# FFN down projection: seven-product block scheme for the four-tile parts of the hidden dimension

A Trainium2 kernel in Tile, reviewed for correctness before it was run.

## The reference

~~~python
import math
import jax, jax.numpy as jnp
from jax import lax
import numpy as np
D_MODEL = 1024
BATCH = 1
SEQ = 512
DEPTH = 1
ATTN_HEADS = 8
ATTN_QK_DIM = 32
ATTN_V_DIM = 2 * ATTN_QK_DIM
ATTN_WIDTH = ATTN_HEADS * ATTN_V_DIM
Q_BLOCK = 128
SSM_HEADS = 16
SSM_HEAD_DIM = 64
SSM_WIDTH = SSM_HEADS * SSM_HEAD_DIM
SSM_GROUPS = 2
SSM_HEADS_PER_GROUP = SSM_HEADS // SSM_GROUPS
SSM_STATE = 128
CONV_WIDTH = 4
CHUNK = 128
MIX_WIDTH = ATTN_WIDTH + SSM_WIDTH
D_FF = 2816
EPS = 1e-6
Q_COLS = ATTN_HEADS * 2 * ATTN_QK_DIM
K_COLS = ATTN_HEADS * 2 * ATTN_QK_DIM
V_COLS = ATTN_WIDTH
Z_COLS = SSM_WIDTH
XBC_COLS = SSM_WIDTH + 2 * SSM_GROUPS * SSM_STATE
DT_COLS = SSM_HEADS
IN_COLS = Q_COLS + K_COLS + V_COLS + Z_COLS + XBC_COLS + DT_COLS
IN_SPLITS = (Q_COLS, Q_COLS + K_COLS, Q_COLS + K_COLS + V_COLS,
             Q_COLS + K_COLS + V_COLS + Z_COLS,
             Q_COLS + K_COLS + V_COLS + Z_COLS + XBC_COLS)
kernel_name = 'hymba_diffattn_ssd_macaron_layer'
def rms_norm(x, g):
    xf = x.astype(jnp.float32)
    y = xf * lax.rsqrt(jnp.mean(xf * xf, axis=-1, keepdims=True) + EPS)
    return (y * g.astype(jnp.float32)).astype(x.dtype)
def swiglu(h, w_gate, w_up, w_down):
    return (jax.nn.silu(h @ w_gate) * (h @ w_up)) @ w_down
def alibi_slopes(n):
    return jnp.asarray(2.0 ** (-8.0 * np.arange(1, n + 1) / n), dtype=jnp.float32)
def diff_attention(q, k, v, lam, subln_g, lambda_init):
    b, s, _ = q.shape
    f32 = jnp.float32
    q = q.astype(f32).reshape(b, s, ATTN_HEADS, 2, ATTN_QK_DIM) * (ATTN_QK_DIM ** -0.5)
    k = k.astype(f32).reshape(b, s, ATTN_HEADS, 2, ATTN_QK_DIM)
    v = v.astype(f32).reshape(b, s, ATTN_HEADS, ATTN_V_DIM).transpose(0, 2, 1, 3)
    q1, q2 = q[..., 0, :].transpose(0, 2, 1, 3), q[..., 1, :].transpose(0, 2, 1, 3)
    k1, k2 = k[..., 0, :].transpose(0, 2, 1, 3), k[..., 1, :].transpose(0, 2, 1, 3)
    slopes = alibi_slopes(ATTN_HEADS)
    kpos = jnp.arange(s)
    nb = s // Q_BLOCK
    def to_blocks(t):
        return t.reshape(b, ATTN_HEADS, nb, Q_BLOCK, ATTN_QK_DIM).transpose(2, 0, 1, 3, 4)
    def block(args):
        q1b, q2b, start = args
        qpos = start + jnp.arange(Q_BLOCK)
        dist = qpos[:, None] - kpos[None, :]
        causal = dist >= 0
        bias = -slopes[:, None, None] * dist.astype(f32)
        def probs(qb, kk):
            sc = jnp.einsum('bhqd,bhkd->bhqk', qb, kk) + bias
            return jax.nn.softmax(jnp.where(causal, sc, -jnp.inf), axis=-1)
        a = probs(q1b, k1) - lam * probs(q2b, k2)
        return jnp.einsum('bhqk,bhkv->bhqv', a, v)
    starts = jnp.arange(nb) * Q_BLOCK
    o = lax.map(block, (to_blocks(q1), to_blocks(q2), starts))
    o = o.transpose(1, 0, 3, 2, 4).reshape(b, s, ATTN_HEADS, ATTN_V_DIM)
    o = rms_norm(o, subln_g) * (1.0 - lambda_init)
    return o.reshape(b, s, ATTN_WIDTH)
def causal_depthwise_conv(u, w, bias):
    c = u.shape[-1]
    out = lax.conv_general_dilated(u, w[:, None, :], window_strides=(1,),
                                   padding=[(CONV_WIDTH - 1, 0)],
                                   dimension_numbers=('NWC', 'WIO', 'NWC'),
                                   feature_group_count=c)
    return out + bias
def segsum(a):
    t = a.shape[-1]
    rep = jnp.broadcast_to(a[..., :, None], a.shape + (t,))
    rep = jnp.where(jnp.tril(jnp.ones((t, t), dtype=bool), -1), rep, 0.0)
    ss = jnp.cumsum(rep, axis=-2)
    return jnp.where(jnp.tril(jnp.ones((t, t), dtype=bool)), ss, -jnp.inf)
def ssd_chunked(x, a, bm, cm):
    b, s = x.shape[:2]
    c = s // CHUNK
    x = x.reshape(b, c, CHUNK, SSM_GROUPS, SSM_HEADS_PER_GROUP, SSM_HEAD_DIM)
    a = a.reshape(b, c, CHUNK, SSM_GROUPS, SSM_HEADS_PER_GROUP).transpose(0, 3, 4, 1, 2)
    bm = bm.reshape(b, c, CHUNK, SSM_GROUPS, SSM_STATE)
    cm = cm.reshape(b, c, CHUNK, SSM_GROUPS, SSM_STATE)
    a_cs = jnp.cumsum(a, axis=-1)
    decay = jnp.exp(segsum(a))
    cb = jnp.einsum('bclgn,bcsgn->bgcls', cm, bm)
    y_diag = jnp.einsum('bgjcls,bcsgjp->bclgjp', cb[:, :, None] * decay, x)
    decay_states = jnp.exp(a_cs[..., -1:] - a_cs)
    states = jnp.einsum('bclgn,bgjcl,bclgjp->bcgjpn', bm, decay_states, x)
    states = jnp.concatenate([jnp.zeros_like(states[:, :1]), states], axis=1)
    decay_chunk = jnp.exp(segsum(jnp.pad(a_cs[..., -1], ((0, 0), (0, 0), (0, 0), (1, 0)))))
    states = jnp.einsum('bgjzc,bcgjpn->bzgjpn', decay_chunk, states)[:, :-1]
    y_off = jnp.einsum('bclgn,bcgjpn,bgjcl->bclgjp', cm, states, jnp.exp(a_cs))
    return (y_diag + y_off).reshape(b, s, SSM_GROUPS, SSM_HEADS_PER_GROUP, SSM_HEAD_DIM)
def ssd_mixer(z, xbc, dt, conv_w, conv_b, dt_bias, a_log, d_skip, norm_g):
    b, s, _ = z.shape
    f32 = jnp.float32
    xbc = jax.nn.silu(causal_depthwise_conv(xbc, conv_w, conv_b))
    xs, bm, cm = jnp.split(xbc, [SSM_WIDTH, SSM_WIDTH + SSM_GROUPS * SSM_STATE], axis=-1)
    xs = xs.astype(f32).reshape(b, s, SSM_GROUPS, SSM_HEADS_PER_GROUP, SSM_HEAD_DIM)
    bm = bm.astype(f32).reshape(b, s, SSM_GROUPS, SSM_STATE)
    cm = cm.astype(f32).reshape(b, s, SSM_GROUPS, SSM_STATE)
    dt = jax.nn.softplus(dt.astype(f32) + dt_bias.astype(f32)).reshape(b, s, SSM_GROUPS, SSM_HEADS_PER_GROUP)
    a = -jnp.exp(a_log.astype(f32)).reshape(SSM_GROUPS, SSM_HEADS_PER_GROUP)
    y = ssd_chunked(xs * dt[..., None], a * dt, bm, cm)
    y = y + xs * d_skip.astype(f32).reshape(SSM_GROUPS, SSM_HEADS_PER_GROUP, 1)
    y = y.reshape(b, s, SSM_WIDTH) * jax.nn.silu(z.astype(f32))
    y = rms_norm(y.reshape(b, s, SSM_GROUPS, SSM_WIDTH // SSM_GROUPS),
                 norm_g.reshape(SSM_GROUPS, SSM_WIDTH // SSM_GROUPS))
    return y.reshape(b, s, SSM_WIDTH).astype(z.dtype)
def hybrid_layer(x, ffn1_pre_g, ffn1_w_gate, ffn1_w_up, ffn1_w_down, ffn1_post_g,
                 mix_pre_g, w_in, lambda_q1, lambda_k1, lambda_q2, lambda_k2, attn_subln_g,
                 conv_w, conv_b, dt_bias, a_log, d_skip, ssm_norm_g, w_out, mix_post_g,
                 ffn2_pre_g, ffn2_w_gate, ffn2_w_up, ffn2_w_down, ffn2_post_g, lambda_init):
    h = rms_norm(x, ffn1_pre_g)
    x = x + 0.5 * rms_norm(swiglu(h, ffn1_w_gate, ffn1_w_up, ffn1_w_down), ffn1_post_g)
    h = rms_norm(x, mix_pre_g)
    proj = h @ w_in
    q, k, v, z, xbc, dt = jnp.split(proj, IN_SPLITS, axis=-1)
    f32 = jnp.float32
    lam = (jnp.exp(jnp.sum(lambda_q1.astype(f32) * lambda_k1.astype(f32)))
           - jnp.exp(jnp.sum(lambda_q2.astype(f32) * lambda_k2.astype(f32))) + lambda_init)
    attn = diff_attention(q, k, v, lam, attn_subln_g, lambda_init).astype(x.dtype)
    ssm = ssd_mixer(z, xbc, dt, conv_w, conv_b, dt_bias, a_log, d_skip, ssm_norm_g)
    mixed = jnp.concatenate([attn, ssm], axis=-1) @ w_out
    x = x + rms_norm(mixed, mix_post_g)
    h = rms_norm(x, ffn2_pre_g)
    x = x + 0.5 * rms_norm(swiglu(h, ffn2_w_gate, ffn2_w_up, ffn2_w_down), ffn2_post_g)
    return x
def setup_inputs(seed: int = 0) -> dict:
    key = jax.random.key(seed)
    ks = jax.random.split(key, 28)
    f32 = jnp.float32
    def normal(k, shape, scale):
        return jax.random.normal(k, shape, f32) * scale
    def gain(k, shape):
        return 1.0 + 0.05 * jax.random.normal(k, shape, f32)
    L = DEPTH
    u = jax.random.uniform(ks[15], (L, SSM_HEADS), f32)
    dt0 = jnp.exp(u * (math.log(0.1) - math.log(0.001)) + math.log(0.001))
    dt_bias = dt0 + jnp.log(-jnp.expm1(-dt0))
    return {
        'x': normal(ks[0], (BATCH, SEQ, D_MODEL), 1.0),
        'ffn1_pre_g': gain(ks[1], (L, D_MODEL)),
        'ffn1_w_gate': normal(ks[2], (L, D_MODEL, D_FF), D_MODEL ** -0.5),
        'ffn1_w_up': normal(ks[3], (L, D_MODEL, D_FF), D_MODEL ** -0.5),
        'ffn1_w_down': normal(ks[4], (L, D_FF, D_MODEL), D_FF ** -0.5),
        'ffn1_post_g': gain(ks[5], (L, D_MODEL)),
        'mix_pre_g': gain(ks[6], (L, D_MODEL)),
        'w_in': normal(ks[7], (L, D_MODEL, IN_COLS), D_MODEL ** -0.5),
        'lambda_q1': normal(ks[8], (L, ATTN_QK_DIM), 0.1),
        'lambda_k1': normal(ks[9], (L, ATTN_QK_DIM), 0.1),
        'lambda_q2': normal(ks[10], (L, ATTN_QK_DIM), 0.1),
        'lambda_k2': normal(ks[11], (L, ATTN_QK_DIM), 0.1),
        'attn_subln_g': gain(ks[12], (L, ATTN_V_DIM)),
        'conv_w': normal(ks[13], (L, CONV_WIDTH, XBC_COLS), CONV_WIDTH ** -0.5),
        'conv_b': normal(ks[14], (L, XBC_COLS), 0.02),
        'dt_bias': dt_bias,
        'a_log': jnp.log(jax.random.uniform(ks[16], (L, SSM_HEADS), f32, 1.0, 16.0)),
        'd_skip': 1.0 + 0.1 * jax.random.normal(ks[17], (L, SSM_HEADS), f32),
        'ssm_norm_g': gain(ks[18], (L, SSM_WIDTH)),
        'w_out': normal(ks[19], (L, MIX_WIDTH, D_MODEL), MIX_WIDTH ** -0.5),
        'mix_post_g': gain(ks[20], (L, D_MODEL)),
        'ffn2_pre_g': gain(ks[21], (L, D_MODEL)),
        'ffn2_w_gate': normal(ks[22], (L, D_MODEL, D_FF), D_MODEL ** -0.5),
        'ffn2_w_up': normal(ks[23], (L, D_MODEL, D_FF), D_MODEL ** -0.5),
        'ffn2_w_down': normal(ks[24], (L, D_FF, D_MODEL), D_FF ** -0.5),
        'ffn2_post_g': gain(ks[25], (L, D_MODEL)),
    }
def reference(x, ffn1_pre_g, ffn1_w_gate, ffn1_w_up, ffn1_w_down, ffn1_post_g,
              mix_pre_g, w_in, lambda_q1, lambda_k1, lambda_q2, lambda_k2, attn_subln_g,
              conv_w, conv_b, dt_bias, a_log, d_skip, ssm_norm_g, w_out, mix_post_g,
              ffn2_pre_g, ffn2_w_gate, ffn2_w_up, ffn2_w_down, ffn2_post_g):
    for i in range(DEPTH):
        lambda_init = 0.8 - 0.6 * math.exp(-0.3 * i)
        x = hybrid_layer(x, ffn1_pre_g[i], ffn1_w_gate[i], ffn1_w_up[i], ffn1_w_down[i], ffn1_post_g[i],
                         mix_pre_g[i], w_in[i], lambda_q1[i], lambda_k1[i], lambda_q2[i], lambda_k2[i],
                         attn_subln_g[i], conv_w[i], conv_b[i], dt_bias[i], a_log[i], d_skip[i],
                         ssm_norm_g[i], w_out[i], mix_post_g[i],
                         ffn2_pre_g[i], ffn2_w_gate[i], ffn2_w_up[i], ffn2_w_down[i], ffn2_post_g[i],
                         lambda_init)
    return x
_drawn_inputs = setup_inputs
def setup_inputs(seed=0):
    import zlib
    import numpy as np
    out = dict(_drawn_inputs(seed))
    spreads = {}
    factors = {'lambda_q1': 4.219,
     'lambda_k1': 8.0,
     'lambda_k2': 3.18,
     'attn_subln_g': 3.612,
     'conv_b': 3.25,
     'ffn2_post_g': 3.545,
     'ssm_norm_g': 3.011}
    for name, (base, spread) in spreads.items():
        noise = np.random.default_rng([zlib.crc32(name.encode()), seed]).standard_normal(out[name].shape)
        drawn = base * np.exp(spread * noise) if base else spread * noise
        out[name] = __import__('jax').numpy.asarray(drawn.astype(out[name].dtype))
    for name, factor in factors.items():
        out[name] = (out[name] * factor).astype(out[name].dtype)
    return out
~~~

## The kernel before

This version passed the check below.

~~~python
from contextlib import nullcontext
import concourse.bass as bass
from concourse import mybir
from concourse.masks import make_identity
F32 = mybir.dt.float32
F32R = mybir.dt.float32r
AF = mybir.ActivationFunctionType
ALU = mybir.AluOpType
AX = mybir.AxisListType
PSUM = bass.MemoryType.PSUM
P = 128
D = 1024
S = 512
NT = S // P
KT = D // P
DFF = 2816
EPS = 1e-6
LAMBDA_INIT = 0.2
Q0, K0, V0, Z0, X0, B0, C0, DT0 = 0, 512, 1024, 1536, 2560, 3584, 3840, 4096
NEG = -1.0e38
class Layer:
    def __init__(s, tc, pool, psum, dram):
        s.tc, s.nc, s.pool, s.psum, s.dram = tc, tc.nc, pool, psum, dram
        s.n = 0
        s.fg, s.lag = [], 0
    def t(s, shape, dt, tag, bufs=1):
        s.n += 1
        return s.pool.tile(shape, dt, tag=tag, name=f"{tag}_{s.n}", bufs=bufs)
    def blk(s, shape, dt=F32):
        return s.t(shape, dt, "blk", 12)
    def k4(s, shape, dt=F32, tag="ka"):
        return s.t(shape, dt, tag, {"ka": 3, "kb": 3, "kc": 2, "bc": 2}[tag])
    def m(s, shape=(P, S), dt=F32, tag="m"):
        return s.t(list(shape), dt, tag, {"m": 2, "at": 2, "cv": 2, "dd": 1}[tag])
    def sm(s, n, bufs=2, tag=None, dt=F32):
        return s.t([P, n], dt, tag or f"sm{n}", bufs)
    def pa(s):
        s.n += 1
        return s.psum.tile([P, S], F32, tag="pa", name=f"pa_{s.n}", bufs=3)
    def pb(s):
        s.n += 1
        return s.psum.tile([P, S], F32, tag="pb", name=f"pb_{s.n}", bufs=2)
    def po(s):
        s.n += 1
        return s.psum.tile([P, S], F32, tag="po", name=f"po_{s.n}", bufs=1)
    def pt(s):
        s.n += 1
        return s.psum.tile([P, S], F32, tag="pt", name=f"pt_{s.n}", bufs=2)
    def consts(s):
        nc = s.nc
        s.ident = s.t([P, P], F32, "ident")
        make_identity(nc, s.ident)
        s.mhalf = s.t([P, 32], F32, "mhalf")[:, :8]
        nc.gpsimd.memset(s.mhalf, -0.5)
    def mixer_consts(s, conv_w, conv_b, dt_bias, a_log, d_skip, subln, norm_g, lq1, lk1, lq2, lk2):
        nc = s.nc
        s.ones = s.t([P, P], F32, "ones")
        nc.gpsimd.memset(s.ones, 1.0)
        s.u1 = s.t([P, P], F32, "u1")
        nc.gpsimd.affine_select(s.u1, s.ones, pattern=[[-1, P]], base=-1, channel_multiplier=1,
                                compare_op=ALU.is_ge, fill=0.0)
        s.u2 = s.t([P, P], F32, "u2")
        nc.gpsimd.affine_select(s.u2, s.ones, pattern=[[1, P]], base=0, channel_multiplier=-1,
                                compare_op=ALU.is_ge, fill=0.0)
        rows = s.m((P, P))
        nr = 61 + 8
        nc.sync.dma_start(rows[0:48, :], conv_w.rearrange("k (t p) -> (k t) p", p=P))
        nc.sync.dma_start(rows[48:60, :], conv_b.rearrange("o (t p) -> (o t) p", p=P))
        nc.sync.dma_start(rows[60:61, 0:64], subln)
        nc.sync.dma_start(rows[60:61, 64:128], subln)
        nc.sync.dma_start(rows[61:69, :], norm_g.rearrange("o (t p) -> (o t) p", p=P))
        ps = s.pb()
        nc.tensor.transpose(ps[:, :nr], rows[:nr, :], s.ident[:nr, :nr])
        s.cols = s.t([P, nr], F32, "cols")
        nc.vector.tensor_scalar_mul(s.cols, ps[:, :nr], 0.5)
        nc.vector.tensor_scalar_mul(s.cols[:, 60:61], ps[:, 60:61], 1.0 - LAMBDA_INIT)
        row = s.m((1, 48 + 128))
        nc.sync.dma_start(row[:, 0:16], dt_bias)
        nc.sync.dma_start(row[:, 16:32], a_log)
        nc.sync.dma_start(row[:, 32:48], d_skip)
        for i, l in enumerate((lq1, lq2, lk1, lk2)):
            nc.sync.dma_start(row[:, 48 + 32 * i:80 + 32 * i], l)
        lam = s.t([1, 4], F32, "lam")
        nc.vector.tensor_mul(row[:, 48:112], row[:, 48:112], row[:, 112:176])
        nc.vector.tensor_reduce(lam[:, 0:2], row[:, 48:112].rearrange("p (a b) -> p a b", a=2),
                                axis=AX.X, op=ALU.add)
        nc.scalar.activation(lam[:, 0:2], lam[:, 0:2], AF.Exp)
        nc.scalar.activation(row[:, 16:32], row[:, 16:32], AF.Exp)
        nc.vector.tensor_scalar(row[:, 48:49], lam[:, 1:2], lam[:, 0:1], -LAMBDA_INIT,
                                op0=ALU.subtract, op1=ALU.add)
        s.prm = s.t([P, 49], F32, "prm")
        ps = s.pb()
        nc.tensor.matmul(ps[:, 0:49], s.ones[0:1, :], row[:, 0:49], start=True, stop=True)
        nc.vector.tensor_copy(s.prm, ps[:, 0:49])
        s.nlam = s.prm[:, 48:49]
        s.qscale = s.t([P, 4], F32, "qscale")
        s.nslope = s.t([P, 48], F32, "nslope")[:, :16]
        for h in range(8):
            lo = (h % 2) * 64
            nc.gpsimd.memset(s.qscale[lo:lo + 64, h // 2:h // 2 + 1], 32.0 ** -0.5 * 2.0 ** (h + 1))
            nc.gpsimd.memset(s.nslope[:, 2 * h:2 * h + 2], -2.0 ** -(h + 1))
    def bcast(s, ap):
        nc = s.nc
        t = s.k4([P, D])
        nc.sync.dma_start(t, ap.broadcast_to([P, D]))
        return t
    def rstd(s, ss, n, mul=1.0, eps=EPS):
        nc = s.nc
        r = s.sm(1, 8, "r")
        nc.gpsimd.tensor_scalar(r, ss, mul / n, eps, op0=ALU.mult, op1=ALU.add)
        s.pow = nc.gpsimd.tensor_tensor(r, r, s.mhalf[:, :1], op=ALU.pow).ins
        return r
    def sumsq(s, ap, n):
        junk = s.k4([P, D], tag="kb") if n == D else s.m((P, n))
        ss = s.sm(1, 8, "ss")
        s.nc.scalar.activation(junk, ap, AF.Square, accum_out=ss)
        return ss
    def prenorm_T(s, xt, t, g, h, bank=None, first=False):
        nc = s.nc
        r = s.rstd(s.sumsq(xt, D), D)
        hx = s.k4([P, D], tag="kb")
        for c in (slice(0, S), slice(S, D)) if first else (slice(0, D),):
            nc.vector.scalar_tensor_tensor(hx[:, c], xt[:, c], r, g[:, c], op0=ALU.mult, op1=ALU.mult)
        for b in range(2):
            ps = (bank or s.pt)()
            for i in range(4):
                ins = nc.tensor.transpose(ps[:, i * P:(i + 1) * P], hx[:, (4 * b + i) * P:(4 * b + i + 1) * P], s.ident)
            p3 = ps.rearrange("p (k t) -> p k t", k=4)
            hi, lo = h[b][0][:, :, t * P:(t + 1) * P], h[b][1][:, :, t * P:(t + 1) * P]
            s.after = nc.scalar.copy(hi, p3).ins, nc.vector.tensor_sub(lo, p3, hi).ins
        return ins.ins
    def new_h(s):
        return [[s.blk([P, 4, S], F32R) for _ in range(2)] for _ in range(2)]
    def hk(s, h, k):
        return h[k // 4][0][:, k % 4, :], h[k // 4][1][:, k % 4, :]
    def split(s, raw, shape):
        hi = s.t(shape, F32R, "whi", 4)
        s.nc.scalar.copy(hi, raw)
        lo = s.t(shape, F32R, "wlo", 4)
        s.nc.vector.tensor_sub(lo, raw, hi)
        return hi, lo
    def raw(s, shape):
        return s.t(shape, F32, "raw", 4)
    def load_cols(s, w, c0, n):
        r = s.raw([P, KT, n])
        s.nc.sync.dma_start(r, w[:, c0:c0 + n].rearrange("(kt p) f -> p kt f", p=P))
        return r
    def mm3(s, ps, a, b, first, last):
        mm = s.nc.tensor.matmul
        if s.lag and len(s.fg) >= s.lag:
            with s.tc.issue_after(s.fg[-s.lag]):
                mm(ps, a[0], b[0], start=first, stop=False)
        else:
            mm(ps, a[0], b[0], start=first, stop=False)
        mm(ps, a[0], b[1], start=False, stop=False)
        return mm(ps, a[1], b[0], start=False, stop=last).ins
    def load_j(s, w, j, after=None):
        r = s.load_cols(w, j * P, P)
        if after is None:
            return s.split(r, [P, KT, P])
        with s.tc.issue_after(after[0]), s.tc.issue_after(after[1]):
            return s.split(r, [P, KT, P])
    def ffn(s, x, h, wg, wu, wd, gain, finish, prepare, fetch=(), late=()):
        nc = s.nc
        acc = [s.blk([P, 2, D]) for _ in range(2)]
        parts = [(0, 2), (2, 4), (6, 4), (10, 4), (14, 8)]
        assert sum(n for _, n in parts) == DFF // P
        banks = {}
        def product(ps, w, cols, by_pass=False, behind=None):
            ws = [(w[0][:, k, :], w[1][:, k, :]) for k in range(KT)]
            hs = [[a[:, cols] for a in s.hk(h, k)] for k in range(KT)]
            if not by_pass:
                for k in range(KT):
                    with s.tc.issue_after(behind) if behind is not None and k >= 5 else nullcontext():
                        s.mm3(ps[:, cols], ws[k], hs[k], k == 0, k == KT - 1)
                return
            for i, (a, b) in enumerate(((0, 0), (1, 0), (0, 1))):
                for k in range(KT):
                    nc.tensor.matmul(ps[:, cols], ws[k][a], hs[k][b], start=i + k == 0, stop=i == 2 and k == KT - 1)
        lead = [(j, w) for j in range(2) for w in (wg, wu)]
        lw = {}
        after, ins = s.after, None
        for half in range(2):
            for i, (j, w) in enumerate(lead):
                if half == 0:
                    lw[i] = s.load_j(w, j, after if i in late else None)
                    if i == 1:
                        for f in fetch:
                            f()
                    banks[i] = s.pa() if i < 3 else s.po()
                if half == 0 and i == len(lead) - 1:
                    ins = prepare()
                product(banks[i], lw[i], slice(256 * half, 256 * half + 256), i == 0, ins if half == 0 else None)
        for pi, (j0, n) in enumerate(parts):
            hid = {}
            for j in range(j0, j0 + n):
                if (j - j0) % 2 == 0:
                    hb = s.blk([P, 4, S], F32R)
                if j < 2:
                    pg, pu = banks[2 * j], banks[2 * j + 1]
                else:
                    g, u = s.load_j(wg, j), s.load_j(wu, j)
                    pg, pu = s.pa(), s.pa()
                    product(pg, g, slice(0, S))
                    product(pu, u, slice(0, S))
                sg, pr = s.m(tag="cv"), s.m(tag="at")
                nc.scalar.activation(sg, pg, AF.Silu)
                nc.vector.tensor_mul(pr, sg, pu)
                hh, hl = hb[:, 2 * ((j - j0) % 2), :], hb[:, 2 * ((j - j0) % 2) + 1, :]
                nc.scalar.copy(hh, pr)
                nc.vector.tensor_sub(hl, pr, hh)
                hid[j] = (hh, hl)
            if pi == len(parts) - 1:
                gain()
                s.halves(acc, lambda c: s.load_half(wd, j0 * P, n // 2, slice(c * S, (c + 1) * S)),
                         lambda k: hid[j0 + k], n // 2, ((s.pb, s.pb, s.pa, s.po), (s.pa, s.pa, s.pb, s.pb)),
                         gain, finish)
                continue
            wt = {}
            for j in range(j0, j0 + n):
                rd = s.raw([P, D])
                nc.sync.dma_start(rd, wd[j * P:(j + 1) * P, :])
                wt[j] = s.split(rd, [P, D])
            for t in range(NT):
                ts = slice(t * P, (t + 1) * P)
                pd = [s.pb(), s.pb()] if t % 2 == 0 else [s.pa(), s.po()]
                for j in range(j0, j0 + n):
                    hh, hl = hid[j]
                    wh, wl = wt[j]
                    f, l = j == j0, j == j0 + n - 1
                    for a, w, st, sp in ((hh, wh, f, False), (hh, wl, False, False), (hl, wh, False, l)):
                        for c in range(2):
                            nc.tensor.matmul(pd[c], a[:, ts], w[:, c * S:(c + 1) * S], start=st, stop=sp)
                at = acc[t // 2][:, t % 2, :]
                for c in range(2):
                    a = at[:, c * S:(c + 1) * S]
                    if pi == 0:
                        nc.scalar.copy(a, pd[c])
                    else:
                        nc.vector.tensor_add(a, a, pd[c])
    def halves(s, acc, load, op, pairs, banks, gain, finish, step=None):
        ss = [s.sm(2, 8, "ss2") for _ in range(NT)]
        behind, hold, ps = None, [], {}
        for c in range(2):
            cs = slice(c * S, (c + 1) * S)
            wt = load(c)
            for b, t in [(b, t) for b in range(pairs) for t in range(NT)] if c == 0 else [(None, t) for t in range(NT)]:
                if c == 1 or b == 0:
                    ps[t] = banks[c][t]()
                if step is not None and b == 1:
                    step(t)
                ts = slice(t * P, (t + 1) * P)
                ks = [range(pairs), range(pairs, 2 * pairs)] if c == 1 else [(2 * b, 2 * b + 1)]
                for i, kk in enumerate(ks):
                    if c == 1 and t == NT - 1 and hold[i] is not None:
                        behind = hold[i]
                    with s.tc.issue_after(behind) if behind is not None else nullcontext():
                        for k in kk:
                            o, w = op(k), wt[k // 2]
                            ins = s.mm3(ps[t], (o[0][:, ts], o[1][:, ts]), (w[0][:, k % 2, :], w[1][:, k % 2, :]),
                                        k == 0, k == 2 * pairs - 1)
                    behind = ins
                if c == 0 and b < pairs - 1:
                    continue
                at = acc[t // 2][:, t % 2, :]
                s.nc.vector.tensor_add(at[:, cs], at[:, cs], ps[t])
                s.nc.scalar.activation(s.m(), at[:, cs], AF.Square, accum_out=ss[t][:, c:c + 1])
                if c == 0:
                    s.nc.vector.tensor_mul(at[:, cs], at[:, cs], gain()[:, cs])
                else:
                    hold.append(finish(t, at, ss[t]))
    def postnorm(s, at, ss, g, xin, xout, half, out=None):
        nc = s.nc
        nc.vector.tensor_add(ss[:, 0:1], ss[:, 0:1], ss[:, 1:2])
        r = s.rstd(ss[:, 0:1], D, 4.0, 4.0 * EPS) if half else s.rstd(ss[:, 0:1], D)
        nc.vector.tensor_mul(at[:, S:], at[:, S:], g[:, S:])
        for cs in (slice(0, D),) if out is None else (slice(0, S), slice(S, D)):
            nc.vector.scalar_tensor_tensor(xout[:, cs], at[:, cs], r, xin[:, cs], op0=ALU.mult, op1=ALU.add)
            if out is not None:
                out(cs)
    def proj_T(s, w, c0, evac):
        st = {}
        def load():
            st["w"] = s.split(s.load_cols(w, c0, P), [P, KT, P])
        def mm():
            ps = s.pa()
            wt = st["w"]
            for k in range(KT):
                s.mm3(ps, (wt[0][:, k, :], wt[1][:, k, :]), s.hk(s.h, k), k == 0, k == KT - 1)
                if k == 3:
                    yield
            evac(ps)
            yield
        return load, mm
    def proj_N(s, w, c0, evac):
        st = []
        def load():
            for b in range(4):
                r = s.raw([P, 2, S])
                s.nc.sync.dma_start(r, w[b * 2 * P:(b + 1) * 2 * P, c0:c0 + S].rearrange("(kt p) f -> p kt f", p=P))
                st.append(s.split(r, [P, 2, S]))
        def mm():
            for t in range(NT):
                ps = s.pa()
                for k in range(KT):
                    h = s.hk(s.h, k)
                    a = (h[0][:, t * P:(t + 1) * P], h[1][:, t * P:(t + 1) * P])
                    wt = st[k // 2]
                    s.mm3(ps, a, (wt[0][:, k % 2, :], wt[1][:, k % 2, :]), k == 0, k == KT - 1)
                    if k == 3:
                        yield
                evac(t, ps)
                yield
        return load, mm
    def units(s, lst):
        if lst:
            lst[0][0]()
        for i, (_, mm) in enumerate(lst):
            if i + 1 < len(lst):
                lst[i + 1][0]()
            yield from mm()
    def evac_q(s, j, part):
        nc = s.nc
        def f(ps):
            hl = s.k4([P, 2, S], F32R, "kc")
            hi, lo = hl[:, 0, :], hl[:, 1, :]
            if part == 0:
                sc = s.qscale[:, j:j + 1]
                nc.scalar.activation(hi, ps, AF.Copy, scale=sc)
                nc.vector.scalar_tensor_tensor(lo, ps, sc, hi.bitcast(F32), op0=ALU.mult, op1=ALU.subtract)
            else:
                nc.scalar.copy(hi, ps)
                nc.vector.tensor_sub(lo, ps, hi)
            st = s.blk([96, 4, S], F32R)
            for i in range(4):
                for b, src in enumerate(((0, 1, 0), (0, 0, 1))[part]):
                    nc.sync.dma_start(st[32 * b:32 * b + 32, i, :].bitcast(F32), hl[32 * i:32 * i + 32, src, :].bitcast(F32))
            s.qk[j, part] = st
        return f
    def evac_conv(s, ti, out):
        nc = s.nc
        def f(ps):
            c, th = s.m(tag="cv"), s.m(tag="cv")
            col = lambda k: s.cols[:, 12 * k + ti:12 * k + ti + 1]
            nc.scalar.activation(c, ps, AF.Identity, scale=col(3), bias=col(4))
            for d in range(1, 4):
                nc.vector.scalar_tensor_tensor(c[:, d:], ps[:, :S - d], col(3 - d), c[:, d:],
                                               op0=ALU.mult, op1=ALU.add)
            nc.scalar.activation(th, c, AF.Tanh)
            nc.vector.scalar_tensor_tensor(out(), th, 1.0, c, op0=ALU.add, op1=ALU.mult)
        return f
    def evac_z(s, g):
        nc = s.nc
        def f(t, ps):
            if t == 0:
                s.z[g] = s.blk([P, 4, S])
            th = s.m(tag="cv")
            nc.scalar.activation(th, ps, AF.Tanh, scale=0.5)
            nc.vector.scalar_tensor_tensor(s.z[g][:, t, :], th, 1.0, ps, op0=ALU.add, op1=ALU.mult)
        return f
    def evac_v(s):
        def f(t, ps):
            if t == 0:
                s.v = s.blk([P, 4, S])
            s.nc.scalar.copy(s.v[:, t, :], ps)
        return f
    def xs_out(s, g, i):
        def f():
            if g not in s.xs:
                s.xs[g] = s.blk([P, 4, S])
            return s.xs[g][:, i, :]
        return f
    def bc_out(s, g, i):
        def f():
            if g not in s.bc:
                s.bc[g] = s.k4([P, 2, S], tag="bc")
            return s.bc[g][:, i, :]
        return f
    def xbc_units(s, w, g):
        u = [s.proj_T(w, (B0, C0)[i] + g * P, s.evac_conv(8 + 2 * i + g, s.bc_out(g, i))) for i in range(2)]
        return u + [s.proj_T(w, X0 + g * S + i * P, s.evac_conv(4 * g + i, s.xs_out(g, i))) for i in range(4)]
    def dt_unit(s, w):
        nc = s.nc
        st = {}
        def load():
            r, wt = s.m((P, KT * 16), tag="at"), s.m((P, KT, 32), F32R, "cv")
            r = r.rearrange("p (k f) -> p k f", k=KT)
            nc.sync.dma_start(r, w[:, DT0:DT0 + 16].rearrange("(kt p) f -> p kt f", p=P))
            nc.vector.tensor_copy(wt[:, :, :16], r)
            nc.vector.tensor_sub(wt[:, :, 16:], r, wt[:, :, :16])
            st["w"] = wt
        def mm():
            ps = s.pa()
            wt = st["w"]
            for k in range(KT):
                nc.tensor.matmul(ps[:32, :], wt[:, k, :], s.hk(s.h, k)[0], start=k == 0, stop=False, skip_group_check=True)
            for k in range(KT):
                nc.tensor.matmul(ps[:16, :], wt[:, k, :16], s.hk(s.h, k)[1], start=False, stop=k == KT - 1,
                                 skip_group_check=True)
            dT = s.m((32, S))
            nc.scalar.copy(dT, ps[:32, :])
            pd = s.pt()
            for t in range(NT):
                nc.tensor.transpose(pd[:, t * 32:(t + 1) * 32], dT[:, t * P:(t + 1) * P], s.ident[:32, :32])
            s.decays(pd)
            yield
        return load, mm
    def decays(s, ps):
        nc = s.nc
        v = nc.vector
        n = NT * 16
        b3 = lambda ap: ap.rearrange("p (t h) -> p t h", t=NT)
        parts = ps[:, :2 * n].rearrange("p (t h) -> p t h", t=NT)
        prm = lambda i: s.prm[:, 16 * i:16 * i + 16].unsqueeze(1).broadcast_to([P, NT, 16])
        tmp = s.m((P, 5 * n))
        xb, e, u, q, p = (tmp[:, i * n:(i + 1) * n] for i in range(5))
        s.dt, s.a = s.sm(n, 1, "dt"), s.sm(n, 1, "a")
        v.tensor_tensor(b3(xb), parts[:, :, 16:], prm(0), op=ALU.add)
        v.tensor_add(b3(xb), b3(xb), parts[:, :, :16])
        v.scalar_tensor_tensor(e, xb, -1.0, xb, op0=ALU.mult, op1=ALU.min)
        nc.scalar.activation(e, e, AF.Exp)
        v.tensor_scalar_add(u, e, 2.0)
        v.reciprocal(u, u)
        v.tensor_mul(u, u, e)
        v.tensor_mul(q, u, u)
        v.tensor_scalar(p, q, 1.0 / 15, 1.0 / 13, op0=ALU.mult, op1=ALU.add)
        for c in (11, 9, 7, 5, 3, 1):
            v.tensor_mul(p, p, q)
            v.tensor_scalar_add(p, p, 1.0 / c)
        v.scalar_tensor_tensor(p, p, 2.0, u, op0=ALU.mult, op1=ALU.mult)
        v.scalar_tensor_tensor(s.dt, xb, 0.0, p, op0=ALU.max, op1=ALU.add)
        v.scalar_tensor_tensor(b3(s.a), b3(s.dt), -1.0, prm(1), op0=ALU.mult, op1=ALU.mult)
        s.u1r = s.sm(P, 1, "u1r", F32R)
        v.tensor_copy(s.u1r, s.u1)
        hi, lo = s.sm(n, 1, "ah", F32R), s.sm(n, 1, "al", F32R)
        v.tensor_copy(hi, s.a)
        v.tensor_sub(lo, s.a, hi)
        s.a2 = [hi.bitcast(F32), lo.bitcast(F32)]
        pd = s.pb()
        for i, w in enumerate((s.u2, s.u1, s.ones)):
            nc.tensor.matmul(pd[:, i * n:(i + 1) * n], w, s.a, start=True, stop=True)
        s.dec = s.sm(3 * n, 1, "dec")
        nc.scalar.activation(s.dec, pd[:, :3 * n], AF.Exp)
    def attention(s, depth, need):
        nc = s.nc
        st, s1, po = {}, {}, {}
        def scores(j, qb):
            need(j)
            qs, ks = s.qk[j, 0], s.qk[j, 1]
            if qb == 0:
                s1[j] = s.sm(8, 8, "s1")
            w = (qb + 1) * P
            e = [s.k4([P, 2, S], tag=t) for t in ("ka", "kb")]
            mx, se = s.sm(4, 4, "mx"), s.sm(4, 4, "se")
            for i in range(4):
                ps = s.pb()
                ins = nc.tensor.matmul(ps[:, :w], qs[:, i, qb * P:(qb + 1) * P], ks[:, i, :w], start=True, stop=True)
                nc.vector.tensor_tensor_reduce(out=e[i // 2][:, i % 2, :w], in0=ps[:, :w], in1=s.dist[:, S - w:], scale=1.0,
                                               scalar=-3.0e38, op0=ALU.add, op1=ALU.max, accum_out=mx[:, i:i + 1])
            nc.vector.tensor_mul(mx, mx, s.nslope[:, 4 * j:4 * j + 4])
            for i in range(4):
                nc.scalar.activation(e[i // 2][:, i % 2, :w], e[i // 2][:, i % 2, :w], AF.Exp, scale=2.0 ** -(2 * j + i // 2 + 1),
                                     bias=mx[:, i:i + 1], accum_out=se[:, i:i + 1])
            c = s.sm(2, 4, "c2")
            sv = se.rearrange("p (h m) -> p h m", m=2)
            nc.vector.reciprocal(c, sv[:, :, 1])
            nc.vector.scalar_tensor_tensor(c, c, s.nlam, sv[:, :, 0], op0=ALU.mult, op1=ALU.mult)
            nc.vector.tensor_copy(s1[j][:, 2 * qb:2 * qb + 2], sv[:, :, 0])
            for hh in range(2):
                nc.vector.scalar_tensor_tensor(e[hh][:, 0, :w], e[hh][:, 1, :w], c[:, hh:hh + 1],
                                               e[hh][:, 0, :w], op0=ALU.mult, op1=ALU.add)
            st[j, qb] = e
            s.fg.append(ins.ins)
        def values(j, qb):
            if qb == 0:
                po[j] = s.po()
            e = st.pop((j, qb))
            n = qb + 1
            for hh in range(2):
                at = s.m(tag="at")
                ps = s.pt()
                for kb in range(n):
                    nc.tensor.transpose(ps[:, kb * P:(kb + 1) * P], e[hh][:, 0, kb * P:(kb + 1) * P], s.ident)
                nc.scalar.copy(at[:, :n * P], ps[:, :n * P])
                h = 2 * j + hh
                o = po[j][:, (2 * qb + hh) * 64:(2 * qb + hh + 1) * 64]
                for kb in range(n):
                    ins = nc.tensor.matmul(o, at[:, kb * P:(kb + 1) * P], s.v[:, kb, h * 64:(h + 1) * 64],
                                           start=kb == 0, stop=kb == n - 1)
            s.fg.append(ins.ins)
        def norm(j):
            sq = s.m()
            nc.scalar.activation(sq, po[j], AF.Square)
            ms, ee = s.sm(8, 2, "ms8"), s.sm(8, 2, "ee8")
            nc.vector.tensor_reduce(ms, sq.rearrange("p (a d) -> p a d", d=64), axis=AX.X, op=ALU.add)
            nc.vector.scalar_tensor_tensor(ee, s1[j], EPS, s1[j], op0=ALU.mult, op1=ALU.mult)
            nc.vector.scalar_tensor_tensor(ms, ms, 1.0 / 64, ee, op0=ALU.mult, op1=ALU.add)
            nc.gpsimd.tensor_tensor(ms, ms, s.mhalf, op=ALU.pow)
            nc.vector.tensor_mul(s.o[:, j, :].rearrange("p (a d) -> p a d", d=64),
                                 po[j].rearrange("p (a d) -> p a d", d=64), ms.unsqueeze(2).broadcast_to([P, 8, 64]))
        steps = [(j, qb) for j in range(4) for qb in range(NT)]
        for i in range(len(steps) + depth):
            if i < len(steps):
                scores(*steps[i])
                yield steps[i][0]
            if i >= depth:
                j, qb = steps[i - depth]
                values(j, qb)
                if qb == NT - 1:
                    norm(j)
                yield j
    def to_T(s, src, col, hi, lo):
        nc = s.nc
        ps = s.pt()
        for t in range(NT):
            nc.tensor.transpose(ps[:, t * P:(t + 1) * P], src(t), s.ident)
        nc.scalar.activation(hi, ps, AF.Copy, scale=col)
        nc.vector.scalar_tensor_tensor(lo, ps, col, hi.bitcast(F32), op0=ALU.mult, op1=ALU.subtract)
    def ssd(s, g):
        nc = s.nc
        v = nc.vector
        xsT, bc, z = s.xs[g], s.bc[g], s.z[g]
        state = s.t([P, S], F32, "state")
        h3 = lambda ap: ap.rearrange("p (h d) -> p h d", h=8)
        def per_head(t):
            return t.unsqueeze(2).broadcast_to([P, 8, 64])
        def decay(c):
            hs = slice(16 * c + 8 * g, 16 * c + 8 * g + 8)
            mvs = []
            for a in s.a2:
                mv = s.k4([P, 8, P], F32R, tag="kb")
                nc.gpsimd.tensor_tensor(mv, s.u2.unsqueeze(1).broadcast_to([P, 8, P]),
                                        a[:, hs].unsqueeze(2).broadcast_to([P, 8, P]), op=ALU.mult)
                mvs.append(mv)
            e = s.k4([P, 8, P], tag="kb")
            cs = slice(c * P, (c + 1) * P)
            pc = s.pt()
            nc.tensor.matmul(pc[:, :P], bc[:, 0, cs], bc[:, 1, cs], start=True, stop=True)
            cbm = s.sm(P, 1, "cbm")
            v.tensor_mul(cbm, pc[:, :P], s.u2)
            for b in range(2):
                ps = s.pb()
                for i, mv in enumerate(mvs):
                    ins = nc.tensor.matmul(ps, s.u1r, mv[:, 4 * b:4 * b + 4, :], start=i == 0, stop=i == len(mvs) - 1)
                nc.scalar.activation(e[:, 4 * b:4 * b + 4, :], ps.rearrange("p (h l) -> p h l", h=4), AF.Exp)
            s.fg.append(ins.ins)
            v.tensor_mul(e, e, cbm.unsqueeze(1).broadcast_to([P, 8, P]))
            return e
        def chunk(c, e):
            n = 64
            hs = slice(16 * c + 8 * g, 16 * c + 8 * g + 8)
            cs = slice(c * P, (c + 1) * P)
            ps = s.pt()
            for i in range(4):
                nc.tensor.transpose(ps[:, i * P:(i + 1) * P], xsT[:, i, cs], s.ident)
            xx = s.k4([P, 2, S], tag="kc")
            v.tensor_mul(h3(xx[:, 0, :]), h3(ps), per_head(s.dt[:, hs]))
            skip = s.m(tag="dd")
            dv = s.prm[:, 32 + 8 * g:40 + 8 * g]
            v.tensor_mul(h3(skip), h3(ps), per_head(dv))
            py = s.po()
            for h in range(8):
                ins = nc.tensor.matmul(py[:, h * 64:(h + 1) * 64], e[:, h, :], xx[:, 0, h * 64:(h + 1) * 64],
                                       start=True, stop=True)
            s.fg.append(ins.ins)
            yield
            if c < NT - 1:
                v.tensor_mul(h3(xx[:, 1, :]), h3(xx[:, 0, :]), per_head(s.dec[:, n + hs.start:n + hs.stop]))
                pb = s.pt()
                nc.tensor.transpose(pb[:, :P], bc[:, 0, cs], s.ident)
                bn = s.sm(P, 1, "bn")
                nc.scalar.copy(bn, pb[:, :P])
            zt = z[:, c, :]
            if c > 0:
                pf = s.pb()
                nc.tensor.matmul(pf, bc[:, 1, cs], state, start=True, stop=True)
                yo = s.m()
                v.tensor_mul(h3(yo), h3(pf), per_head(s.dec[:, hs]))
                v.tensor_add(yo, yo, py)
                v.tensor_add(skip, skip, yo)
            else:
                v.tensor_add(skip, skip, py)
            v.tensor_mul(zt, zt, skip)
            if c < NT - 1:
                pst = s.pb()
                ins = nc.tensor.matmul(pst, bn, xx[:, 1, :], start=True, stop=True)
                s.fg.append(ins.ins)
                if c == 0:
                    nc.scalar.copy(state, pst)
                else:
                    v.tensor_mul(h3(state), h3(state), per_head(s.dec[:, 2 * n + hs.start:2 * n + hs.stop]))
                    v.tensor_add(state, state, pst)
            r = s.rstd(s.sumsq(zt, S), S, 0.25)
            nc.scalar.activation(zt, zt, AF.Copy, scale=r)
            yield
        e = decay(0)
        yield
        for c in range(NT):
            en = decay(c + 1) if c + 1 < NT else None
            yield
            yield from chunk(c, e)
            e = en
    def load_out(s, w, r0):
        wt = []
        for b in range(4):
            r = s.raw([P, D])
            s.nc.sync.dma_start(r, w[r0 + b * P:r0 + (b + 1) * P, :])
            wt.append(s.split(r, [P, D]))
        return wt
    def load_half(s, w, r0, n, cs):
        wt = []
        for b in range(n):
            r = s.raw([P, 2, S])
            s.nc.sync.dma_start(r, w[r0 + b * 256:r0 + (b + 1) * 256, cs].rearrange("(k p) f -> p k f", p=P))
            wt.append(s.split(r, [P, 2, S]))
        return wt
    def out_tile(s, wt, hi, lo, t):
        ts = slice(t * P, (t + 1) * P)
        pd = [s.pa(), s.pa()]
        for k in range(4):
            for c in range(2):
                cs = slice(c * S, (c + 1) * S)
                s.mm3(pd[c], (hi[:, k, ts], lo[:, k, ts]), (wt[k][0][:, cs], wt[k][1][:, cs]), k == 0, k == 3)
        at = s.acc[t // 2][:, t % 2, :]
        for c in range(2):
            s.nc.scalar.copy(at[:, c * S:(c + 1) * S], pd[c])
def mix(fg, bg, ratio):
    due = 0.0
    for _ in fg:
        due += ratio
        while due >= 1.0:
            next(bg, None)
            due -= 1.0
def layer(tc, x_d, ffn1_pre_g, ffn1_w_gate, ffn1_w_up, ffn1_w_down, ffn1_post_g, mix_pre_g, w_in,
          lq1, lk1, lq2, lk2, subln, conv_w, conv_b, dt_bias, a_log, d_skip, norm_g, w_out, mix_post_g,
          ffn2_pre_g, ffn2_w_gate, ffn2_w_up, ffn2_w_down, ffn2_post_g, out):
    nc = tc.nc
    with tc.tile_pool(name="sb", bufs=1) as pool, tc.tile_pool(name="ps", bufs=8, space=PSUM) as psum, \
            tc.tile_pool(name="dr", bufs=1, space=bass.MemoryType.DRAM) as dram:
        s = Layer(tc, pool, psum, dram)
        s.consts()
        x = [s.blk([P, 2, D]) for _ in range(2)]
        xt = lambda x, t: x[t // 2][:, t % 2, :]
        def load_x(t):
            nc.sync.dma_start(xt(x, t), x_d[t * P:(t + 1) * P, :])
        load_x(0)
        g = s.bcast(ffn1_pre_g)
        load_x(1)
        h = s.new_h()
        for t in range(2):
            s.prenorm_T(xt(x, t), t, g, h, (s.pt, s.pb)[t], True)
        start = s.pow
        def rest1():
            for t in range(2, NT):
                ins = s.prenorm_T(xt(x, t), t, g, h, (s.pt, s.pb)[t % 2])
            return ins
        x1_d = dram.tile([S, D], F32, name="x1_d")
        nx = {}
        def gain(key, row, pre=None):
            def f():
                if key not in nx:
                    nx[key] = s.bcast(row)
                    if pre is not None:
                        nx["pre"] = s.bcast(pre)
                return nx[key]
            return f
        def finish1(t, at, ss):
            if t == 0:
                s.h = s.new_h()
            s.postnorm(at, ss, nx["post1"], xt(x, t), xt(x, t), True)
            nc.gpsimd.dma_start(x1_d[t * P:(t + 1) * P, :], xt(x, t))
            return s.prenorm_T(xt(x, t), t, nx["pre"], s.h)
        s.ffn(x, h, ffn1_w_gate, ffn1_w_up, ffn1_w_down, gain("post1", ffn1_post_g, mix_pre_g), finish1, rest1,
              [lambda: load_x(2), lambda: load_x(3)], [1, 2, 3])
        with tc.issue_after(start):
            s.mixer_consts(conv_w, conv_b, dt_bias, a_log, d_skip, subln, norm_g, lq1, lk1, lq2, lk2)
            s.dist = s.m(tag="dd")
            nc.gpsimd.iota(s.dist, pattern=[[1, S]], base=-384, channel_multiplier=-1, allow_small_or_imprecise_dtypes=True)
            nc.gpsimd.affine_select(s.dist, s.dist, pattern=[[-1, S]], base=384, channel_multiplier=1,
                                    compare_op=ALU.is_ge, fill=NEG)
        s.qk, s.xs, s.bc, s.z = {}, {}, {}, {}
        qu = lambda j, part: s.proj_T(w_in, (Q0, K0)[part] + j * P, s.evac_q(j, part))
        run = lambda g: [None for _ in g]
        run(s.units([s.proj_N(w_in, V0, s.evac_v())] + [qu(0, i) for i in range(2)]))
        s.o = s.blk([P, 4, S])
        units = dict(d=s.dt_unit(w_in), z=s.proj_N(w_in, Z0, s.evac_z(0)), y=s.proj_N(w_in, Z0 + S, s.evac_z(1)))
        for j in range(1, 4):
            units[f"q{j}"], units[f"k{j}"] = qu(j, 0), qu(j, 1)
        for g in range(2):
            for i, u in enumerate(s.xbc_units(w_in, g)):
                units[f"{'xw'[g]}{i}"] = u
        def operand(src, col0, step):
            hi, lo = (s.blk([P, 4, S], F32R) for _ in range(2))
            for i in range(4):
                c = col0 + step * i
                s.to_T(lambda t: src(t, i), s.cols[:, c:c + 1], hi[:, i, :], lo[:, i, :])
            return hi, lo
        def attention_out():
            s.acc = [s.blk([P, 2, D]) for _ in range(2)]
            op = operand(lambda t, i: s.o[:, i, t * P:(t + 1) * P], 60, 0)
            wt = s.load_out(w_out, 0)
            yield
            for t in range(NT):
                s.out_tile(wt, *op, t)
                yield
        p1 = attention_out()
        op2 = []
        def stream(names):
            names = names.split()
            i = 0
            while i < len(names):
                j = i
                while j < len(names) and names[j] in units:
                    j += 1
                if j > i:
                    yield from s.units([units[n] for n in names[i:j]])
                    i = j
                    continue
                if names[i] == "P":
                    next(p1)
                else:
                    op2.extend(operand(lambda t, i: s.z[0][:, t, i * P:(i + 1) * P], 61, 1))
                yield
                i += 1
        bg = stream("k1 d q1 q3 z q2 k2 k3 x4 y x1 x3 x5 x0 x2")
        s.lag = 5
        def need(j):
            while (j, 1) not in s.qk:
                next(bg)
        due = 0.0
        for j in s.attention(2, need):
            due += [1.38, 1.17, 0.94, 1.07][j]
            while due >= 1.0:
                next(bg, None)
                due -= 1.0
        run(bg)
        bg = stream("w0 w3 w1 w2 w4 w5 P")
        mix(s.ssd(0), bg, 0.91)
        run(bg)
        bg = stream("P P P O P")
        mix(s.ssd(1), bg, 0.28)
        run(bg)
        s.lag = 0
        hi, lo = (s.blk([P, 4, S], F32R) for _ in range(2))
        x2 = s.acc
        def op3(t):
            ts = slice(t * P, (t + 1) * P)
            ps = s.pt()
            for i in range(4):
                nc.tensor.transpose(ps[:, i * P:(i + 1) * P], s.z[1][:, t, i * P:(i + 1) * P], s.ident)
            for i in range(4):
                col = s.cols[:, 65 + i:66 + i]
                pi = ps[:, i * P:(i + 1) * P]
                nc.scalar.activation(hi[:, i, ts], pi, AF.Copy, scale=col)
                nc.vector.scalar_tensor_tensor(lo[:, i, ts], pi, col, hi[:, i, ts].bitcast(F32),
                                               op0=ALU.mult, op1=ALU.subtract)
        def finish(t, at, ss):
            if t == 0:
                s.h = s.new_h()
            xr = s.k4([P, D], tag="kc")
            nc.sync.dma_start(xr, x1_d[t * P:(t + 1) * P, :])
            s.postnorm(at, ss, nx["post"], xr, at, False)
            if t < 2:
                return s.prenorm_T(xt(x2, t), t, nx["pre"], s.h)
        s.halves(s.acc, lambda c: s.load_half(w_out, S, 4, slice(c * S, (c + 1) * S)),
                 lambda k: [(op2 if k < 4 else (hi, lo))[i][:, k % 4, :] for i in range(2)], 4,
                 ((s.pa, s.pa, s.pa, s.po), (s.pb, s.pb, s.pa, s.pa)),
                 gain("post", mix_post_g, ffn2_pre_g), finish, op3)
        def rest2():
            for t in range(2, NT):
                ins = s.prenorm_T(xt(x2, t), t, nx["pre"], s.h, (s.pt, s.pb)[t % 2])
            return ins
        def finish2(t, at, ss):
            s.postnorm(at, ss, nx["post2"], xt(x2, t), xt(x2, t), True,
                       lambda c: nc.sync.dma_start(out[t * P:(t + 1) * P, c], xt(x2, t)[:, c]))
        s.ffn(x2, s.h, ffn2_w_gate, ffn2_w_up, ffn2_w_down, gain("post2", ffn2_post_g), finish2, rest2)
_INS = ['x', 'ffn1_pre_g', 'ffn1_w_gate', 'ffn1_w_up', 'ffn1_w_down', 'ffn1_post_g', 'mix_pre_g', 'w_in',
        'lambda_q1', 'lambda_k1', 'lambda_q2', 'lambda_k2', 'attn_subln_g', 'conv_w', 'conv_b', 'dt_bias',
        'a_log', 'd_skip', 'ssm_norm_g', 'w_out', 'mix_post_g', 'ffn2_pre_g', 'ffn2_w_gate', 'ffn2_w_up',
        'ffn2_w_down', 'ffn2_post_g']
def arrange(inputs):
    import numpy as _np
    got = {}
    for name in _INS:
        a = _np.ascontiguousarray(inputs[name])
        got[name] = a.reshape(-1, a.shape[-1])
    return got
def kernel(**inputs):
    import numpy as _np
    import concourse.bacc as _bacc
    import concourse.tile as _tile
    from concourse.bass_utils import run_bass_kernel_spmd as _run
    nc = _bacc.Bacc("TRN2", target_bir_lowering=False, num_devices=1)
    arrays, args = {}, []
    for name, a in arrange(inputs).items():
        arrays[f"in_{name}_dram"] = a
        args.append(nc.dram_tensor(f"in_{name}_dram", a.shape, mybir.dt.from_np(a.dtype), kind="ExternalInput").ap())
    args.append(nc.dram_tensor("out_0_dram", (S, D), F32, kind="ExternalOutput").ap())
    with _tile.TileContext(nc, schedule_with_timeline_sim=True) as tc:
        layer(tc, *args)
    r = _run(nc, [arrays], core_ids=[0])
    return r.results[0]["out_0_dram"].reshape(1, S, D)
~~~

## The change

The three middle parts of each FFN, which hold four hidden tiles each, now form their down projection with the Winograd variant of Strassen's scheme. Seven block products replace eight, with tokens, hidden tiles and output columns each cut in two. Sums of hidden blocks are formed in fp32 as each pair of tiles is finished, and sums of weight blocks are formed in the raw load buffers, except T2, which takes a `ka` tile. Both are then split into high and low F32R parts as before. Shared partial sums stay in PSUM and are added into `acc` at several stages, which saves TensorE passes.

~~~diff
--- before.py
+++ after.py
@@ -206,16 +206,25 @@
                 sg, pr = s.m(tag="cv"), s.m(tag="at")
                 nc.scalar.activation(sg, pg, AF.Silu)
                 nc.vector.tensor_mul(pr, sg, pu)
                 hh, hl = hb[:, 2 * ((j - j0) % 2), :], hb[:, 2 * ((j - j0) % 2) + 1, :]
-                nc.scalar.copy(hh, pr)
-                nc.vector.tensor_sub(hl, pr, hh)
+                c = slice(0, 256) if n == 4 and (j - j0) % 2 == 0 else slice(0, S)
+                nc.scalar.copy(hh[:, c], pr[:, c])
+                nc.vector.tensor_sub(hl[:, c], pr[:, c], hh[:, c])
                 hid[j] = (hh, hl)
+                if n == 4:
+                    if (j - j0) % 2 == 0:
+                        even = pr
+                    else:
+                        hid[j, "S"] = s.sums_of_hidden(even, pr)
             if pi == len(parts) - 1:
                 gain()
                 s.halves(acc, lambda c: s.load_half(wd, j0 * P, n // 2, slice(c * S, (c + 1) * S)),
                          lambda k: hid[j0 + k], n // 2, ((s.pb, s.pb, s.pa, s.po), (s.pa, s.pa, s.pb, s.pb)),
                          gain, finish)
+                continue
+            if n == 4:
+                s.down7(acc, hid, wd, j0)
                 continue
             wt = {}
             for j in range(j0, j0 + n):
                 rd = s.raw([P, D])
@@ -232,13 +241,68 @@
                         for c in range(2):
                             nc.tensor.matmul(pd[c], a[:, ts], w[:, c * S:(c + 1) * S], start=st, stop=sp)
                 at = acc[t // 2][:, t % 2, :]
                 for c in range(2):
-                    a = at[:, c * S:(c + 1) * S]
-                    if pi == 0:
-                        nc.scalar.copy(a, pd[c])
-                    else:
-                        nc.vector.tensor_add(a, a, pd[c])
+                    nc.scalar.copy(at[:, c * S:(c + 1) * S], pd[c])
+    def sums_of_hidden(s, even, odd):
+        v = s.nc.vector
+        f = s.k4([P, 4, 256], tag="kb")
+        a11, a21, a12, a22 = even[:, :256], even[:, 256:], odd[:, :256], odd[:, 256:]
+        v.tensor_add(f[:, 0, :], a21, a22)
+        v.tensor_sub(f[:, 1, :], f[:, 0, :], a11)
+        v.tensor_sub(f[:, 2, :], a11, a21)
+        v.tensor_sub(f[:, 3, :], a12, f[:, 1, :])
+        hi, lo = s.k4([P, 4, 256], F32R, "kc"), s.k4([P, 4, 256], F32R, "bc")
+        s.nc.scalar.copy(hi, f)
+        v.tensor_sub(lo, f, hi)
+        return hi, lo
+    def down7(s, acc, hid, wd, j0):
+        nc, v = s.nc, s.nc.vector
+        rows = wd[j0 * P:(j0 + 4) * P, :].rearrange("(q e p) f -> e p q f", e=2, p=P)
+        B = {}
+        for e, c in ((0, 0), (1, 0), (0, 1), (1, 1)):
+            r = s.raw([P, 2, S])
+            nc.sync.dma_start(r, rows[e][:, :, c * S:(c + 1) * S])
+            B[10 * e + c + 11] = r
+        def blocks(q):
+            (eh, el), (oh, ol), (sh, sl) = hid[j0 + 2 * q], hid[j0 + 2 * q + 1], hid[j0 + 2 * q + 1, "S"]
+            A = {11: (eh[:, :256], el[:, :256]), 12: (oh[:, :256], ol[:, :256]), 22: (oh[:, 256:], ol[:, 256:])}
+            for i in range(4):
+                A[i + 1] = sh[:, i, :], sl[:, i, :]
+            return A
+        A = [blocks(q) for q in range(2)]
+        ps = {}
+        def product(a, w, bank, first, into):
+            for u in range(2):
+                if first:
+                    ps[bank, u] = (s.pb if bank == 0 else s.pt)()
+                ts = slice(u * P, (u + 1) * P)
+                for q in range(2):
+                    ah, al = (x[:, ts] for x in A[q][a])
+                    wh, wl = (x[:, q, :] for x in w)
+                    for x, y in ((ah, wh), (ah, wl), (al, wh)):
+                        nc.tensor.matmul(ps[bank, u], x, y, start=first and q == 0 and x is ah and y is wh,
+                                         stop=q == 1 and x is al, skip_group_check=True)
+                d = acc[into[0]][:, u, into[1] * S:(into[1] + 1) * S]
+                v.tensor_add(d, d, ps[bank, u])
+        w2 = lambda r: s.split(r, [P, 2, S])
+        w11 = w2(B[11])
+        v.tensor_sub(B[11], B[12], B[11])
+        T1 = B[11]
+        T2 = s.k4([P, 2, S])
+        v.tensor_sub(T2, B[22], T1)
+        w21 = w2(B[21])
+        v.tensor_sub(B[12], B[22], B[12])
+        T3 = B[12]
+        v.tensor_sub(B[21], B[21], T2)
+        T4 = B[21]
+        product(11, w11, 0, True, (0, 0))
+        product(12, w21, 1, True, (0, 0))
+        product(2, w2(T2), 0, False, (0, 1))
+        product(1, w2(T1), 2, True, (1, 1))
+        product(3, w2(T3), 0, False, (1, 1))
+        product(4, w2(B[22]), 2, False, (0, 1))
+        product(22, w2(T4), 0, False, (1, 0))
     def halves(s, acc, load, op, pairs, banks, gain, finish, step=None):
         ss = [s.sm(2, 8, "ss2") for _ in range(NT)]
         behind, hold, ps = None, [], {}
         for c in range(2):
~~~

## The check

The check is the build for the chip, then a run in the instruction-level simulator with its race detector on. The run must end, and the outputs must be finite and agree with the reference within bounds. The ways it can end:

A. it passes
B. a data race: two accesses to the same memory (SBUF, PSUM or DRAM) that nothing orders, a PSUM bank conflict among them
C. a semaphore race: a wait that different increments can meet, or an increment or clear that is not ordered with a wait and can change what the wait sees
D. deadlock or hang: instructions wait on each other for ever, whether the build finds the cycle, the simulator stops, or the run times out
E. NaN or inf turns up in an output or on the way
F. wrong values: finite, but they differ from the reference by more than the check allows
G. a read of memory that was never written or still holds another tile's data, or an access out of bounds
H. the build refuses the kernel: no space, an operand or instruction that the hardware rules do not allow, or a check of the builder such as low-precision accumulation
I. the chip stops the program with an error

## The review, before the run

**Algebra.** `f[0..3]` are S1=A21+A22, S2=S1−A11, S3=A11−A21 and S4=A12−S2. The weights give T1=B12−B11, T2=B22−T1, T3=B22−B12, and `T4` holds B21−T2, the negated usual form.
- Bank 0 runs through P1, P1+S2T2, +S3T3, then +A22(B21−T2). Bank 2 holds S1T1, then +S4B22.
- C11 receives P1 and A12B21.
- C12 receives (P1+S2T2) and (S1T1+S4B22).
- C22 receives S1T1 and (P1+S2T2+S3T3).
- C21 receives the final bank 0. All four match Winograd with correct signs.

**Indices.** `"(q e p) f -> e p q f"` maps row q·256+e·128+p, which is tile j0+2q+e. The key `10 * e + c + 11` gives 11, 21, 12, 22. `acc[into[0]][:, u, ...]` agrees with `acc[t // 2][:, t % 2, :]`. Removing the add branch from the old loop is safe because only part 0 (n=2) still reaches it.

**In-place weights.** `w11 = w2(B[11])` is coded before `v.tensor_sub(B[11], B[12], B[11])`, and `w21` before `B[21]` is overwritten. `B[12]` is used for T1 before it becomes T3, and `B[22]` is never changed. Tile orders the DVE overwrite behind the ScalarE read in `split`.

**PSUM continuation (least trusted place).** Bank 0 is stopped, read by `v.tensor_add(d, d, ps[bank, u])`, then extended with `start=False`. The Trainium skill's PSUM page says `last_mm` has no effect and that a matmul without `first_mm` adds where the bit is set. VectorE accesses leave the bits alone. The first product covers all 128×512 elements, and each tile is a whole 2 KiB bank, so no other group's start clears it. Every group is stopped before its read, and `skip_group_check=True` allows the reopening. Tile sees each later matmul as a write after the DVE read and makes PE wait.

**PSUM slots.** Bank 0 takes both `pb` slots for the whole call. Bank 1 takes both `pt` slots and is dead after `product(12, ...)`, and bank 2 then reuses them. Gate and up use `pa`. Nothing inside `down7` asks for a third `pb` or `pt`.

**SBUF slots, live in code order.**
- `raw`: exactly four B tiles of 4; no other raw tile is needed until the call ends.
- `whi`/`wlo`: at most two live of 4.
- `at`: `even` and the odd `pr`, 2 of 2, both released after `sums_of_hidden`.
- `kc` and `bc`: one tile per q, 2 of 2, last read by products 3 and 4. The mixer's `kc`/`bc` tiles fall wholly after ffn1 or before ffn2.
- `kb`: one of 3.
- `ka`: T2 plus at most two gains, 3 of 3. In ffn2 both gains have had their last use by `rest2`.
- `blk`: x 2, h 4, acc 2, hidden 2, so 10 of 12.

First writes follow code order within each tag, so the earliest unfinished instruction can always get its slot and no cycle arises. All new tiles are 1024 four-byte elements, like their tag mates, so no space is added.

**Uninitialised reads.** For even tiles only columns 0:256 of `hh`/`hl` are written. `blocks` reads `eh[:, :256]` and `el[:, :256]` only; column 256 onward is read only from the odd tile, which is written in full. S2, S3 and S1 take the even tile's second half from fp32 `pr`, which is complete.

**Flags.** `start` is true once per first product and u (`q == 0`, `ah`, `wh`); `stop` is true only on the q=1 `al` pass. The generator's `x` does not leak into the loop variable.

**Operand rules.** Each `tensor_add` has at most one PSUM input, within the one-PSUM-input limit for VectorE in the skill's PSUM page. Matmul operands are F32R tiles written by a rounding copy or subtract, as in `split`. The DMA has 128 partitions first and contiguous 512-element runs.

**Numerics.** Block sums are fp32, and each product keeps the three-term hi/lo form. Winograd cancellation raises rounding error by a modest factor over 512 hidden rows per call, from a level close to fp32.

Residual doubt: the simulator's treatment of a reopened group, and any unusually tight bound.

A 0.87, B 0.02, C 0.01, D 0.03, E 0.01, F 0.03, G 0.01, H 0.02, I 0.00

Forecast: A.

## The result

The version passed the check. It also gave the right result on a Trainium2 chip.

## Which parts matter

Each of these was run through the same check:

- the change without its part at lines 218 to 218 (from `continue`) of the kernel before: read memory that it had not written, or went out of bounds ("RuntimeError: Attempt to read data for sbuf tensor blk_71_484 (id: 56) accessed memory that's uninitialized")

## Why

**Half-written even tiles.** In the four-tile parts, `c = slice(0, 256) if n == 4 and (j - j0) % 2 == 0 else slice(0, S)` leaves columns 256 to 511 of an even tile's `hh` and `hl` unwritten. This is safe because those parts go to `s.down7(acc, hid, wd, j0)`. There `blocks` takes only `eh[:, :256]` and `el[:, :256]` from the even tile. The even tile's second token half enters only through the block sums, which read the fp32 `pr`.

The run with a part left out decides this point. Without the insertion that calls `down7`, the four-tile parts fall into the old loop. That loop reads `a[:, ts]` for all four values of `t`, and t = 2 and 3 are columns 256 to 511. The simulator stopped with "accessed memory that's uninitialized" on a `blk` tile, the tag of `hb`.

**PSUM kept open across reads.** Bank 0 carries four products, in the order 11, 2, 3, 22, and each of its two tiles is read by `v.tensor_add(d, d, ps[bank, u])` after each of them. Bank 2 carries products 1 and 4.

The add-or-overwrite bits are changed only by TensorE, so the VectorE read leaves the sum extendable. `start=first and q == 0 and x is ah and y is wh` is true once per bank and `u`. Each tile is `[P, S]` fp32, one whole bank, so no other tile's start can clear its bits. A start on every product would have dropped P1 from the later sums (not run). Tile orders each later matmul behind the VectorE read of the same tile.

**Weights changed in place.** `w11 = w2(B[11])` stands before `v.tensor_sub(B[11], B[12], B[11])`, and `w21 = w2(B[21])` before B[21] is overwritten. T2 is formed while B[22] is still original, and B[22] is not written after its load. Tile makes each overwrite wait for the reads coded before it. Moving a split below its subtraction would give finite wrong products (not run).

**Slots.** `raw` has four slots and the four B tiles take them all. `split` asks only for `whi` and `wlo`, so no fifth raw tile is needed before the call ends. Bank 0 holds both `pb` slots. Bank 1 holds both `pt` slots until its adds, after which bank 2 takes them, and every bank-1 access stands before bank 2's first write in code order. `even` and the odd `pr` fill the two `at` slots until `sums_of_hidden` has read them. The two `q` pairs fill `kc` and `bc`.

**Accumulator start.** `down7` only adds to `acc`. Part 0 has n = 2, still uses the old loop and copies into every quarter of `acc` first. Giving part 0 four tiles would have sent it to `down7` and made the first add read unwritten memory (not run).

**Algebra.** With `T4` stored as B21−T2, all four output quadrants close with additions alone, which is what accumulating in PSUM needs.

**Not settled.** The margin to the bounds is not shown, so the cost of the block sums in rounding is unknown. No run tests the start flags, the order of the splits or the need for `skip_group_check=True` separately.

## On a chip

A simulator pass alone would leave open whether real PSUM keeps a partial sum extendable after VectorE has read it in mid-accumulation; the Trainium skill's "PSUM — Partial Sum Buffer" page says hardware allows a synchronised read of that kind and that VectorE does not change the bits. Here the stated result settles it for this version, which gave the right result on a Trainium2 chip. Nothing shown says how far that result lay from the bounds.

## The review in hindsight

The forecast was right. Two steps decided it. Under uninitialised reads it matched the columns written, "only columns 0:256 of `hh`/`hl`", against every reader in `blocks`. The run without the call to `down7` shows that a reader of the other columns breaks the half writes.

The other step was the PSUM continuation, named as the least trusted place. The review worked through which engine can change the bits, how often start is set and how large each tile is, and did not stop at the unusual `skip_group_check=True`. It also wrote out the seven products against the four quadrants with the sign of `T4`, which closed the chance of wrong values by algebra.

One thing was only half said. It noted that dropping the add branch is safe because only part 0 reaches the old loop. It did not say the reverse: `down7` never initialises `acc` and relies on part 0 having copied into it. The conclusion is not affected.

## What to carry to other kernels

When a change writes only part of a tile, list every reader of that tile on every branch and compare columns; a branch still on the old path can read unwritten memory, as the run without the new call did. When a PSUM sum is read and then extended, check that start is set on the sum's first matmul and on none after it, that no other group's start falls in that bank while the sum is in use, and that each extending matmul is ordered after the read. VectorE reads and writes do not change the bits that decide between adding and overwriting.
